# A change to a kernel

A Trainium2 kernel in Tile. Each change is traced through the code before it is run; then its result is given, and at the end why.

## The inputs

From the reference program:

~~~python
D_MODEL = 1024
BATCH = 1
SEQ = 512
DEPTH = 1
HEAD_DIM = 64
BLK = 128
RMS_EPS = 1e-6
NSA_HEADS = 8
NSA_KV_GROUPS = 2
NSA_CMP_LEN = 32
NSA_CMP_STRIDE = 16
NSA_CMP_HIDDEN = 256
NSA_SLC_LEN = 64
NSA_N_SEL = 16
NSA_WINDOW = 512
DIL_CONFIGS = ((128, 1), (512, 4), (2048, 16))
DIL_HEADS_PER_GROUP = 4
DIL_HEADS = DIL_HEADS_PER_GROUP * len(DIL_CONFIGS)
D_FF = ((8 * D_MODEL // 3 + 127) // 128) * 128
Q_NSA = NSA_HEADS * HEAD_DIM
KV_NSA = NSA_KV_GROUPS * HEAD_DIM
GATE_NSA = NSA_HEADS * 3
QKV_DIL = DIL_HEADS * HEAD_DIM
IN_DIM = Q_NSA + 6 * KV_NSA + GATE_NSA + 3 * QKV_DIL + 2 * D_MODEL
DIL_OUT = DIL_HEADS_PER_GROUP * HEAD_DIM
kernel_name = "hybrid_nsa_dilated_macaron_block"
_drawn_inputs = setup_inputs
def setup_inputs(seed: int = 0) -> dict:
    key = jax.random.key(seed)
    ks = iter(jax.random.split(key, 32))
    def w(shape, fan_in):
        return jax.random.normal(next(ks), (DEPTH,) + shape, jnp.float32) * fan_in ** -0.5
    def gain():
        return 1.0 + 0.01 * jax.random.normal(next(ks), (DEPTH, D_MODEL), jnp.float32)
    inp = {}
    inp["x"] = jax.random.normal(next(ks), (BATCH, SEQ, D_MODEL), jnp.float32)
    inp["ffn1_pre"] = gain()
    inp["ffn1_post"] = gain()
    inp["ffn1_w_gate"] = w((D_MODEL, D_FF), D_MODEL)
    inp["ffn1_w_up"] = w((D_MODEL, D_FF), D_MODEL)
    inp["ffn1_w_down"] = w((D_FF, D_MODEL), D_FF)
    inp["mix_pre"] = gain()
    inp["mix_post"] = gain()
    inp["w_in"] = w((D_MODEL, IN_DIM), D_MODEL)
    inp["nsa_pe_k"] = 0.1 * jax.random.normal(next(ks), (DEPTH, NSA_CMP_LEN, HEAD_DIM), jnp.float32)
    inp["nsa_w_ck1"] = w((NSA_CMP_LEN * HEAD_DIM, NSA_CMP_HIDDEN), NSA_CMP_LEN * HEAD_DIM)
    inp["nsa_w_ck2"] = w((NSA_CMP_HIDDEN, HEAD_DIM), NSA_CMP_HIDDEN)
    inp["nsa_pe_v"] = 0.1 * jax.random.normal(next(ks), (DEPTH, NSA_CMP_LEN, HEAD_DIM), jnp.float32)
    inp["nsa_w_cv1"] = w((NSA_CMP_LEN * HEAD_DIM, NSA_CMP_HIDDEN), NSA_CMP_LEN * HEAD_DIM)
    inp["nsa_w_cv2"] = w((NSA_CMP_HIDDEN, HEAD_DIM), NSA_CMP_HIDDEN)
    inp["w_nsa_o"] = w((Q_NSA, D_MODEL), Q_NSA)
    inp["w_dil_o"] = w((DIL_OUT, D_MODEL), DIL_OUT)
    inp["w_mix_out"] = w((D_MODEL, D_MODEL), D_MODEL)
    inp["ffn2_pre"] = gain()
    inp["ffn2_post"] = gain()
    inp["ffn2_w_gate"] = w((D_MODEL, D_FF), D_MODEL)
    inp["ffn2_w_up"] = w((D_MODEL, D_FF), D_MODEL)
    inp["ffn2_w_down"] = w((D_FF, D_MODEL), D_FF)
    return inp
def setup_inputs(seed=0):
    import zlib
    import numpy as np
    out = dict(_drawn_inputs(seed))
    spreads = {}
    factors = {'ffn1_pre': 6.258,
     'ffn1_post': 8.0,
     'mix_pre': 5.249,
     'mix_post': 47.695,
     'nsa_pe_k': 8.0,
     'ffn2_pre': 64.0,
     'ffn2_post': 64.0,
     'nsa_pe_v': 8.0}
    for name, (base, spread) in spreads.items():
        noise = np.random.default_rng([zlib.crc32(name.encode()), seed]).standard_normal(out[name].shape)
        drawn = base * np.exp(spread * noise) if base else spread * noise
        out[name] = __import__('jax').numpy.asarray(drawn.astype(out[name].dtype))
    for name, factor in factors.items():
        out[name] = (out[name] * factor).astype(out[name].dtype)
    return out
~~~

## The kernel

This version passes the check below. Parts that the changes do not touch are left out, as marked.

~~~python
from contextlib import ExitStack
import concourse.bass as bass
import concourse.tile as tile
from concourse import mybir
from concourse.masks import make_identity
F32 = mybir.dt.float32
F32R = mybir.dt.float32r
BF16 = mybir.dt.bfloat16
I32 = mybir.dt.int32
AF = mybir.ActivationFunctionType
OP = mybir.AluOpType
AX = mybir.AxisListType
PSUM = bass.MemoryType.PSUM
P = 128
D = 1024
# ... lines 16 to 60 left out
E_TAGS = ["Q"] * 4 + ["KA"] * 4 + ["KB"] * 4 + ["x"] * 8 + ["of"] * 2
LATER = 3
LATER_TAGS = ["KB"] * 4 + ["x"] * 4, ["KA"] * 2 + ["of"] * 2 + ["x"] * 4 + ["KB"] * 4 + ["x"] * 3 + ["SP"]
T_TAGS = ["SP"] * 11 + ["dm"]
# ... lines 65 to 70 left out
class Layer:
    def __init__(self, ctx, tc, a):
        self.tc, self.nc, self.a = tc, tc.nc, a
        self.pool = ctx.enter_context(tc.tile_pool(name="sb", bufs=1))
# ... lines 75 to 81 left out
        for tag, shape, bufs in (("mhalf", [P, 1], 1), ("mark", [P, 1], 1), ("gcol", [P, KT], 1), ("ssum", [P, NT], 1)):
# ... lines 83 to 98 left out
    def slot(self, tag, dt=F32, shape=(P, S)):
# ... lines 100 to 134 left out
    def split(self, dsthi, dstlo, src):
        self.last_cast = self.nc.scalar.copy(dsthi, src).ins
        self.last_sub = self.nc.vector.tensor_sub(dstlo, src, dsthi.bitcast(F32)).ins
    def wslots(self, src, tags):
        out = [], []
        for h in range(2):
            w = [self.slot(tags[2 * h + i], F32R).rearrange("p (k f) -> p k f", k=4) for i in range(2)]
            self.split(w[0], w[1], src[:, 4 * h:4 * h + 4])
# ... lines 143 to 147 left out
    def wsplit(self, src, shape):
        hi, lo = self.wpair(shape)
        self.split(hi, lo, src)
# ... lines 151 to 204 left out
    def new_xT(self, shift):
        self.xht, self.xlt = self.x_pair(shift)
        self.xh = [self.xht[:, k] for k in range(KT)]
        self.xl = [self.xlt[:, k] for k in range(KT)]
    def squares(self, t):
        return [self.meansq(x, S) for x in self.x[2 * t:2 * t + 2]]
    def norm_steps(self, t, pre, tags):
        nc = self.nc
        xn = self.sbt("tmp", [P, D], bufs=2)
        c = slice(t * P, (t + 1) * P)
        xh, xl = self.xht, self.xlt
        pt = {}
        def scale(h, r):
            hc = slice(h * S, (h + 1) * S)
# ... lines 219 to 225 left out
        def rest(h):
            ks = slice(4 * h, 4 * h + 4)
            nc.vector.tensor_sub(xl[:, ks, c], pt[h].rearrange("p (j c) -> p j c", j=4), xh[:, ks, c].bitcast(F32))
        return scale, transpose, cast, rest
    def norm_T(self, t, pre, tags, sq=None):
        r = self.rstd(sq or self.squares(t))
        scale, transpose, cast, rest = self.norm_steps(t, pre, tags)
        for h in range(2):
            scale(h, r)
        def transposes():
            for h in range(2):
                transpose(h)
                cast(h)
                rest(h)
        return transposes
    def down(self, acts, wload, nk, tail, tags, post, finish):
# ... lines 242 to 245 left out
        for d in range(2):
            banks = [self.bank(tag) for tag in ("TFSV", "TFSS")[d]]
            held = []
            def mm(t, k, w):
                c = slice(t * P, (t + 1) * P)
                hi, lo = acts[k]
                self.mm3(banks[t], hi[:, c], lo[:, c], w[0], w[1], k == 0, k == nk - 1, turn=True)
            for k0 in range(0, nk, 2):
                src = wload(d, k0)
                if d == 1 and k0 >= nk - tail:
                    for j in range(2):
                        w = [self.slot(tags.pop(0), F32R) for _ in range(2)]
                        with tc.issue_after(second[0]), tc.issue_after(second[1]):
                            self.split(w[0], w[1], src[:, j])
# ... lines 260 to 285 left out
    def ring_of(self, gu, wd, td, tiles, loaded):
        NP = NF // 2
        self.order = [((h, p, f), gu[h, p, f]) for p in range(NP) for f in range(2) for h in range(2)][loaded:]
        rows = [(name, k, w) for name, w in (("B11", wd[0, 0]), ("T2", td[0]), ("T3", td[3]), ("T1", td[2]), ("B21", wd[1, 0]),
# ... lines 290 to 316 left out
    def ffn(self, gu, wd, td, post, finish, xsrc, aside=None, opened=None):
        nc = self.nc
        NP = NF // 2
        later = LATER if opened else NP
# ... lines 321 to 325 left out
        def entry(src, slots=False):
            if slots:
                hi, lo = [], []
                for n in range(2):
                    w = [self.slot("SP", F32R) for _ in range(2)]
                    self.split(w[0], w[1], src[:, n * S:(n + 1) * S])
# ... lines 332 to 335 left out
        def mms(w, h, n, b, lo=0, hi=S):
            c = slice(lo, hi)
# ... lines 338 to 341 left out
        def weight_sums(p):
            put = nc.gpsimd.dma_start
            add = lambda dst, src: put(dst, src, accum_op=OP.add)
            part = lambda q, e, h: wd[e, h, :, q]
            new, one, two = p < NP, 0 <= p - 1 < NP, 0 <= p - 2
            if new:
                chains[p] = r = [self.slot("PT") for _ in range(2)]
                for e in range(2):
                    put(r[e], part(p, e, 1))
            if one:
                add(chains[p - 1][0], part(p - 1, 1, 1))
            if two:
                add(chains[p - 2][0], part(p - 2, 1, 0))
            if new:
                add(r[1], part(p, 0, 1))
                add(r[0], part(p, 0, 0))
# ... lines 358 to 361 left out
            if new:
                for e in range(2):
                    put(td[2 + e, :, p], r[e])
        e_tags, t_tags = list(E_TAGS), list(T_TAGS)
        row = opened["row"] if opened else None
# ... lines 367 to 373 left out
        def sums(p, ev, od):
            h = slice(0, 256), slice(256, 512)
            x, y = self.slot(X_TAGS[p] if opened else "CB" if p < KEEP else "PT"), self.slot("ring")
            nc.vector.tensor_sub(x[:, h[0]], ev[:, h[1]], od[:, h[1]])
            nc.vector.tensor_sub(x[:, h[1]], ev[:, h[0]], ev[:, h[1]])
            nc.vector.tensor_sub(ev[:, h[1]], x[:, h[0]], ev[:, h[0]])
            nc.vector.tensor_add(y[:, 0:256], od[:, h[0]], ev[:, h[1]])
            with self.tc.issue_after(self.last_refill):
                nc.sync.dma_start(self.odram[p], od)
                if opened or p < KEEP:
                    nc.sync.dma_start(self.sxdram[p], x)
                else:
                    kept[p] = x
                nc.sync.dma_start(self.ydram[p // 2][:, h[p % 2]], y[:, 0:256])
            E.append(ev)
            if opened:
                sums_behind(ev[:, 0:1], p + 1)
            else:
                self.after(f'pair{p}', ev[:, 0:1])
        def split_even(p):
            if p < later:
                hi, lo = [self.slot(e_tags.pop(0), F32R) for _ in range(2)]
                self.split(hi, lo, E[p])
                E[p] = hi, lo
        def sums_behind(src, n):
            mark = self.sbt("mark", [P, 1])
            behind = nc.gpsimd.tensor_copy(mark, src).ins
            with self.tc.issue_after(behind):
                for q in SUMS[n]:
                    weight_sums(q)
        banks = dict(opened["banks"]) if opened else {}
        if opened:
            tops = opened["tops"]
            sums_behind(row[:, 0:1], 0)
        else:
            ents = []
            self.ring_of(gu, wd, td, [self.raw_tile([2, D]) for _ in range(3)], 0)
            for f in range(2):
                for h in range(2):
                    w = entry(blk(0, h, f), len(ents) == 3)
                    self.refill(blk(0, h, f))
                    ents.append(w)
                    for n in range(2):
                        if h == 0:
                            banks[f, n] = self.bank("TTFS"[2 * f + n])
                        mms(w, h, n, banks[f, n], 0, 2 * P)
                    if len(ents) in (2, 3) and self.pending:
                        self.pending.pop(0)()
            self.spares()
            self.nps = 7
            for f in range(2):
                for h in range(2):
                    for n in range(2):
                        mms(ents[2 * f + h], h, n, banks[f, n], 2 * P, S)
        def entered(p, h, f):
            w = entry(blk(p, h, f))
            self.last_w = w[0][1]
            self.refill(blk(p, h, f))
            return w
        for p in range(PLAIN):
            acts = []
            for f in range(2):
                key = 2 * p + f
                if p:
                    ws = [None if (key, 0) in banks and h == 0 else entered(p, h, f) for h in range(2)]
                    bs = [banks[key, n] if (key, n) in banks else self.bank() for n in range(2)]
                    if f and not opened:
                        with self.tc.issue_after(self.last_sub):
                            rest()
                    for h in range(2):
                        for n in range(2):
                            if ws[h]:
                                mms(ws[h], h, n, bs[n])
                else:
                    bs = [banks[f, n] for n in range(2)]
                act = self.slot("W" if f else "ring")
                if p:
                    swiglu(self.rows_of(act), self.from_turn(bs[0]), self.from_turn(bs[1]), self.rows_of(row) if opened else None)
                elif opened:
                    swiglu(act, bs[0], bs[1], row)
                else:
                    swiglu(self.halves(act), self.halves_from_turn(bs[0]), self.halves_from_turn(bs[1]), None)
# ... lines 456 to 469 stand in the diff
                for j in range(4):
                    self.mm3(b[:, n * 256:(n + 1) * 256], w[0][n][:, j], w[1][n][:, j], tops[top][0](j), tops[top][1](j),
                             start and n == 0 and j == 0, False, True, True)
        def swiglu_half(dst, v, t):
            turned = [self.from_turn(v[:, n * 256:(n + 1) * 256]) for n in range(2)]
            swiglu(self.rows_of(dst[:, t]), *turned, self.rows_of(row[:, t]) if opened else None)
        state = {}
        def prep(p, name):
            st = state.setdefault(p, {})
            if name == "P1":
                src = blk(p, 0, 0)
            elif name == "P2":
                src = blk(p, 1, 0)
            elif name == "P6":
                s1, s2 = [self.sbt("tmp", [P, D], bufs=2) for _ in range(2)]
                nc.vector.tensor_add(s1, blk(p, 0, 1), blk(p, 1, 1))
                nc.vector.tensor_sub(s2, s1, blk(p, 0, 0))
                st["s"] = s1, s2
                src = s2
            elif name == "P5":
                src = st["s"][0]
            elif name == "P7":
                src = blk(p, 0, 1)
            elif name == "P4":
                src = blk(p, 1, 1)
            else:
                src = blk(p, 1, 0)
                nc.vector.tensor_sub(src, src, st["s"][1])
            st[name] = entry(src)
            if name == "P6":
                nc.vector.tensor_sub(blk(p, 0, 1), blk(p, 0, 0), blk(p, 0, 1))
                self.refill(blk(p, 0, 0))
            elif name in ("P7", "P4", "P3"):
                self.refill(src)
        def run(p, name):
            st = state[p]
            w = st.pop(name)
            bank, top = dict(P1="XB11", P2="YB21", P6="XT2", P5="ZT1", P7="XT3", P4="XT4", P3="ZB22")[name][0:1], \
                dict(P1="B11", P2="B21", P6="T2", P5="T1", P7="T3", P4="T4", P3="B22")[name]
            start = name in ("P1", "P2", "P5")
            if start:
                st[bank] = self.bank()
            with self.tc.issue_after(self.last_mm):
                if p == PLAIN and name == "P1":
                    for _ in range(RESET):
                        nc.tensor.matmul(st[bank][:, 0:256], self.last_w[:, 0], self.last_w[:, 2:4].rearrange("p k f -> p (k f)"), start=True, stop=True)
                product(w, top, st[bank], start)
        def finished(i, p, name):
            st = state[p]
            t0, t1 = slice(0, 256), slice(256, 512)
            if name in ("P1", "P6", "P7"):
                v = self.slot("V")
                nc.scalar.copy(v, st["X"])
                st[name + "c"] = v
            if name in ("P2", "P7") and "od" not in st:
                st["ev"] = self.slot(LATER_TAGS[0][p - later] if p >= later else "ring")
                st["od"] = self.slot("W")
            if name == "P2":
                v = st["P1c"]
                nc.vector.tensor_add(v, st["Y"], v)
                swiglu_half(st["ev"], v, t0)
            elif name == "P7":
                nc.vector.tensor_add(v, st["Z"], v)
                swiglu_half(st["od"], v, t1)
            elif name == "P4":
                swiglu_half(st["od"], st["X"], t0)
            elif name == "P3":
                v = st["P6c"]
                nc.vector.tensor_add(v, st["Z"], v)
                swiglu_half(st["ev"], v, t1)
                ev, od = st["ev"], st["od"]
                late.extend(((i + (5 if p == NP - 2 else 1), lambda: sums(p, ev, od)), (i + (5 if p == NP - 2 else 3), lambda: split_even(p))))
                del state[p]
        todo = [(PLAIN, "P1")]
        for p in range(PLAIN, NP):
            if p + 1 < NP:
                todo += [(p, n) for n in ("P2", "P6", "P5", "P7")] + [(p + 1, "P1"), (p, "P4"), (p, "P3")]
            else:
                todo += [(p, n) for n in ("P6", "P5", "P7", "P2", "P4", "P3")]
        done, first = 0, {}
        late = []
        def do_late(i):
            while late and late[0][0] <= i:
                with self.tc.issue_after(self.last_sub):
                    late.pop(0)[1]()
# ... lines 555 to 560 stand in the diff
            run(p, name)
            if p == NP - 1 and name in ("P4", "P3"):
                k0 = 2 * len(first)
                r = self.blocks_of.pop(("B11", k0))
                with self.tc.issue_after(self.last_sub):
                    first[k0] = self.wsplit(r.rearrange("p (k d) -> p k d", d=S), [2, S])
                self.refill(r)
            finished(i, p, name)
        do_late(len(todo) + 3)
        self.ffn_down(first, E, later, kept, wd, td, post, finish, xsrc, aside, opened)
    def xop(self, k, c):
        return [lambda j, v=v: v[k + j][:, c:c + 256] for v in (self.xh, self.xl)]
    def keep_sum(self, tags, parts):
        out = [], []
        for t in parts:
            w = [self.slot(tags.pop(0), F32R).rearrange("p (j c) -> p j c", j=2) for _ in range(2)]
            self.split(w[0], w[1], t)
            for o, v in zip(out, w):
                o.append(v)
        return [lambda j, v=v: v[j // 2][:, j % 2] for v in out]
    def token_sums(self, tags):
        nc = self.nc
        out = {}
        lo, hi = slice(0, 256), slice(256, 512)
        def diff(dst, a, b):
            part = lambda v, k: v[:, k[0]:k[0] + 4, k[1]].bitcast(F32)
            if isinstance(b, tuple):
                t = self.sbt("tmp", [P, 4, 256], bufs=2)
                nc.vector.tensor_sub(t, part(self.xlt, a), part(self.xlt, b))
                nc.vector.tensor_sub(dst, part(self.xht, a), part(self.xht, b))
            else:
                t = part(self.xlt, a)
                nc.vector.tensor_sub(dst, part(self.xht, a), b)
            nc.vector.tensor_add(dst, dst, t)
# ... lines 595 to 610 stand in the diff
        new = lambda: [self.slot("V").rearrange("p (j c) -> p j c", j=2) for _ in range(2)]
        def diff(k, c, b):
            t = new()
            for j in range(4):
                nc.vector.scalar_tensor_tensor(t[j // 2][:, j % 2], xt[k + j][:, c], g[:, k + j:k + j + 1], b(j),
                                               op0=OP.mult, op1=OP.subtract)
            return t
        def less(a, b):
            t = new()
            for j in range(4):
                nc.vector.tensor_sub(t[j // 2][:, j % 2], a(j), b(j))
            return t
        of = lambda t: lambda j: t[j // 2][:, j % 2]
        t1 = less(lambda j: xt[j][:, hi], lambda j: xt[j][:, lo])
        yield
        t3 = diff(4, hi, lambda j: xt[j][:, hi])
        yield
        out["T1"] = self.keep_sum(tags, t1)
        out["T3"] = self.keep_sum(tags, t3)
        yield
        t2 = diff(4, hi, of(t1))
        yield
        out["T2"] = self.keep_sum(tags, t2)
        out["T4"] = diff(4, lo, of(t2))
        yield
    def ffn_down(self, first, E, later, kept, wd, td, post, finish, xsrc, aside, opened):
        nc = self.nc
        NP = NF // 2
        tags = {n: list(v) for n, v in SPLIT_TAGS.items()}
        xh, xl = self.x_pair(0)
        parts = {"X": [], "O": [], "Y": []}
        srcs = [("X", i) for i in range(NP) if i not in kept] + [("O", i) for i in range(NP)] + [("Y", i) for i in range((NP + 1) // 2)]
        staged = {}
        def stage(n):
            for _ in range(n):
                if srcs:
                    nm, i = srcs.pop(0)
                    t = self.slot("SP")
                    d = {"X": self.sxdram, "O": self.odram, "Y": self.ydram}[nm][i]
                    c = slice(0, 256) if nm == "Y" and 2 * i + 1 == NP else slice(0, S)
                    nc.sync.dma_start(t[:, c], d[:, c])
                    staged[nm, i] = t, c
        def split_next(nm):
            i = len(parts[nm])
            if i == (NP if nm != "Y" else (NP + 1) // 2):
                return
            stage(min(2, (STAGED + 2 if opened else STAGED) - len(staged)))
            if nm == "X" and i < KT:
                hi, lo = xh[:, i], xl[:, i]
            else:
                hi, lo = [self.slot(tags[nm].pop(0), F32R) for _ in range(2)]
            if nm == "X" and i in kept:
                src, c = kept[i], slice(0, S)
            else:
                src, c = staged.pop((nm, i))
            self.split(hi[:, c], lo[:, c], src[:, c])
            parts[nm].append((hi, lo))
        ready = {}
        def product(a, wname, after, banks, start, stop, side=None, tail=0, keep=None, between=None, ahead=None):
            held = []
            def mm(t, k, w):
                hi, lo = a(k, t)
                self.mm3(banks[t], hi, lo, w[0], w[1], start and k == 0, stop and k == NP - 1, True, True)
            for k in range(NP):
                if (wname, k) not in ready:
                    r = self.blocks_of.pop((wname, k), None)
                    m = 2 if (wname, k) != ("T4", NP - 1) else 1
                    if r is None:
                        hi, lo = first.pop(k)
                        ws = [(hi[:, j], lo[:, j]) for j in range(m)]
                    else:
                        src = r[:, :m * S].rearrange("p (k d) -> p k d", d=S)
                        if keep and k + m > NP - tail:
                            ws = []
                            for j in range(m):
                                ws.append([self.slot(keep.pop(0), F32R) for _ in range(2)])
                                self.split(ws[j][0], ws[j][1], src[:, j])
                        else:
                            hi, lo = self.wsplit(src, [m, S])
                            ws = [(hi[:, j], lo[:, j]) for j in range(m)]
# ... lines 691 to 717 left out
        def halves_of(k0):
            for k in range(max(later, k0 + 2), min(k0 + 4, NP)):
                hi, lo = [self.slot(e_tags.pop(0), F32R) for _ in range(2)]
                self.split(hi, lo, E[k])
                E[k] = hi, lo
        a = [self.bank("F") for _ in range(2)]
        if opened:
# ... lines 725 to 753 left out
        product(half(E, 256), "T2", "T3", b, True, True, with_last({t: kept_u2(t) for t in range(2)}, sides[1]))
        c = [self.bank("T") for _ in range(2)]
        product(half(parts["X"], 256), "T3", "T1", c, True, False, with_last({t: added_u2(t) for t in range(2)}, sides[2]))
# ... lines 757 to 768 left out
        def square(t, y):
            return self.meansq(y, S, 2.0, scale=opened["cols"][:, t:t + 1] if opened else None)
        def factor(t, parts):
            r = self.rstd(parts, 2.0)
            if opened:
                nc.vector.tensor_mul(r, r, opened["rs"][:, t:t + 1])
# ... lines 775 to 818 left out
    def proj_T(self, src, bank=None, part=None, w=None):
# ... lines 820 to 823 left out
        c = slice(*(part or (0, S)))
        for k in range(KT):
            self.mm3(bank[:, c], w[0][k], w[1][k], self.xh[k][:, c], self.xl[k][:, c], k == 0, k == KT - 1, turn=part is None)
        return bank, w
    def k_parts(self, b, turned):
        nc = self.nc
        src, dst = (self.from_turn, self.rows_of) if turned else (lambda v: v, lambda v: v)
        top, bot = slice(0, 64), slice(64, 128)
# ... lines 832 to 842 left out
    def q_parts(self, b):
        nc = self.nc
        src, dst = self.from_turn, self.rows_of
        top, bot = slice(0, 64), slice(64, 128)
# ... lines 847 to 894 left out
    def blocks(self, which, kc):
# ... lines 896 to 904 left out
        for u in range(4):
            t = self.slot("PT", F32R).rearrange("p (j a m) -> p j a m", j=4, a=2)
            nc.gpsimd.memset(t[:, :, :, m:64].bitcast(F32), 0.0)
            self.split(t[:, :, 0, 0:m], t[:, :, 1, 0:m], gf[:, 4 * u:4 * u + 4].rearrange("p j g b -> p j (g b)"))
# ... lines 909 to 912 left out
    def hidden_early(self, which):
        r = self.raw(self.w_cmp(which)[:, 0:8], [8, 256])
        out = []
        for i in range(0, 8, 2):
            hi, lo = [self.slot("x", F32R).rearrange("p (j n) -> p j n", j=2) for _ in range(2)]
            self.split(hi, lo, r[:, i:i + 2])
# ... lines 919 to 951 left out
    def compressed(self, u1):
# ... lines 953 to 961 left out
        hi, lo = [v.rearrange("p (c b) -> p c b", b=32)[:, :, 0:NCMP] for v in hs]
        nc.scalar.mul(hi, src, 0.5)
        nc.vector.scalar_tensor_tensor(lo, src, 0.5, hi.bitcast(F32), op0=OP.mult, op1=OP.subtract)
        wh, wl = self.wpair([4, P])
        for which, w2 in enumerate((self.a["nsa_w_ck2"][0], self.a["nsa_w_cv2"][0])):
            r2 = self.sbt("w2", [P, 2, 64], bufs=2)
            nc.sync.dma_start(r2, w2.rearrange("(k p) n -> p k n", p=P))
            for i in range(2 - which):
                c = slice(2 * which, 2 * which + 2), slice(64 * i, 64 * i + 64)
                self.split(wh[:, c[0], c[1]], wl[:, c[0], c[1]], r2)
# ... lines 972 to 977 left out
        self.split(self.kcs[:, :, 0], self.kcs[:, :, 1], o.rearrange("p (g b) -> p g b", g=2))
# ... lines 979 to 982 left out
        for half, v in enumerate(self.vcs):
            nc.gpsimd.memset(v.bitcast(F32), 0.0)
            rows = slice(32 * half, 32 * half + 32)
            self.split(v[rows, 0:64], v[rows, 64:128], o[rows])
            far = slice(64 + 32 * half, 96 + 32 * half)
# ... lines 988 to 997 left out
    def v_nsa(self, ws, n=280):
# ... lines 999 to 1001 left out
        for t in range(NT):
            b = self.bank("FFTT"[t])
            for k in range(KT):
                w = ws[k // 3]
                c = slice(t * P, (t + 1) * P)
# ... lines 1007 to 1021 left out
    def cmp_pair(self, i, q):
# ... lines 1023 to 1050 left out
        self.split(both[0:64], both[64:128], tb[0:64])
# ... lines 1052 to 1054 left out
    def hb_scores(self, q, ka, kb, half, w):
        st = self.sbt("st", [P, 2, NT], bufs=4)
        pt = [self.slot("SP") for _ in range(3)]
        for n, ts in ((0, (3,)), (1, (2, 0)), (2, (1,))):
            b = self.bank("S")
            for t in ts:
                _, o = self.PLACE[t]
                ncol = (t + 1) * P
                self.scores(b[:, o:o + ncol], q, ka, kb, half, slice(t * P, (t + 1) * P), slice(0, ncol))
# ... lines 1064 to 1068 left out
    def hb_probs(self, st, pt, gate):
# ... lines 1070 to 1079 left out
        for kbs in ((0,), (1, 3), (2,)):
# ... lines 1081 to 1090 left out
            self.split(hi, lo, b[:, 0:ncols])
            for kk in kbs:
                _, o = self.TPLACE[kk]
                c = slice(o, o + (NT - kk) * P)
# ... lines 1095 to 1102 left out
    def fold(self, dst, half, top, bot):
        nc = self.nc
        rows = slice(64 * half, 64 * half + 64)
# ... lines 1106 to 1139 left out
        qs, cmps, ws, live = {}, {}, {}, {}
# ... lines 1141 to 1185 left out
    def table_sums(self, wd, td, b, step):
        put = self.nc.gpsimd.dma_start
        q = slice(b, min(b + 3, NF // 2))
# ... lines 1189 to 1219 left out
    def mix_token_sums(self, names):
        nc = self.nc
        lo, hi = slice(0, 256), slice(256, 512)
        part = lambda v, k, c: v[:, k:k + 4, c].bitcast(F32)
        new = lambda: self.wide().rearrange("p (j c) -> p j c", j=4)
        def keep(name, t):
            self.tops[name] = self.keep_sum(self.top_tags, [t[:, 0:2], t[:, 2:4]])
        if "T1" in names:
            self.top_tags = ["SP"] * 11 + ["V"] * 4 + ["x"]
            self.tops = dict(B11=self.xop(0, 0), B21=self.xop(4, 0), B22=self.xop(4, 256))
            t = self.t1 = new()
            s = new()
            with self.tc.issue_after(self.last_fold):
                nc.vector.tensor_sub(s, part(self.xlt, 0, hi), part(self.xlt, 0, lo))
                nc.vector.tensor_sub(t, part(self.xht, 0, hi), part(self.xht, 0, lo))
                nc.vector.tensor_add(t, t, s)
            keep("T1", t)
        if "T2" in names:
            self.t2 = new()
            nc.vector.tensor_sub(self.t2, self.t1, part(self.xht, 4, hi))
            nc.vector.tensor_sub(self.t2, self.t2, part(self.xlt, 4, hi))
            keep("T2", self.t2)
        if "T3" in names:
            t, s = new(), new()
            nc.vector.tensor_sub(t, part(self.xht, 4, hi), part(self.xht, 0, hi))
            nc.vector.tensor_sub(s, part(self.xlt, 4, hi), part(self.xlt, 0, hi))
            nc.vector.tensor_add(t, t, s)
            keep("T3", t)
        if "T4" in names:
            nc.vector.scalar_tensor_tensor(self.t2, self.t2, -1.0, part(self.xht, 4, lo), op0=OP.mult, op1=OP.subtract)
            nc.vector.tensor_sub(self.t2, self.t2, part(self.xlt, 4, lo))
            keep("T4", self.t2)
# ... lines 1252 to 1254 left out
    def lot_sums(self, m, step):
        put = self.nc.gpsimd.dma_start
        s1, s2, s4, s3 = [v[:, 2 * m:2 * m + 2] for v in self.ldram]
        part = lambda f, h: self.lot_pair(m, f, h)
        add = lambda dst, src: put(dst, src, accum_op=OP.add)
        if step == 0:
            put(s1, part(1, 0))
            put(s3, part(0, 0))
        elif step == 1:
            put(s2, part(0, 0))
            put(s4, part(0, 1))
        elif step == 3:
            add(s1, part(1, 1))
            add(s3, part(1, 0))
# ... lines 1269 to 1290 left out
    def lot_blocks(self, at, result):
        nc = self.nc
        lot = LOTS[at // 7]
        st, keys = {}, dict(P1=("X", "B11"), P2=("Y", "B21"), P6=("X", "T2"), P5=("Z", "T1"), P7=("X", "T3"), P4=("X", "T4"),
# ... lines 1295 to 1306 left out
        for n, name in enumerate(BLOCKS):
# ... lines 1308 to 1312 left out
            for m in range(2):
                c = slice(m * P, (m + 1) * P)
                for j in range(4):
                    self.mm3(st[key][:, m * 256:(m + 1) * 256], hi[:, j, c], lo[:, j, c], self.tops[top][0](j),
                             self.tops[top][1](j), start and m == 0 and j == 0, False, True, lot > 1)
# ... lines 1318 to 1338 left out
    def dil(self, fillers, early_gates):
# ... lines 1340 to 1372 left out
        def token_rows(g):
            made = {}
            def result(f, half, v, sign):
# ... lines 1376 to 1385 left out
                rows = slice(0, 64), slice(64, 128)
# ... lines 1387 to 1401 left out
            return lambda *v: late.append((done[0] + 1 + 1, lambda: behind(*v)))
# ... lines 1403 to 1411 left out
        def attend(g, j, half):
# ... lines 1413 to 1416 left out
            for half in (half,):
# ... lines 1418 to 1420 left out
                if g == 0:
                    for ts in ((1, 2), (3, 0)):
# ... lines 1423 to 1425 left out
                        for n, t in enumerate(ts):
                            lo = max(0, t - 1) * P
                            ncol = (t + 1) * P - lo
                            o = slice(n * 256, n * 256 + ncol)
                            self.scores(b[:, o], q[half], ka[half], kb, half, slice(t * P, (t + 1) * P), slice(lo, lo + ncol))
# ... lines 1431 to 1434 left out
                else:
                    pt = self.slot("x" if (g == 1 and hh < 3) else ("CB" if (g, hh) == (2, 3) else "CP"))
                    b = self.bank("S")
                    for t in range(NT):
                        o = slice(t * P, (t + 1) * P)
                        self.scores(b[:, o], q[half], ka[half], kb, half, o, o)
                    for t in range(NT):
                        o = slice(t * P, (t + 1) * P)
# ... lines 1443 to 1450 left out
        done = [0]
        late = []
        def blocks(n):
            for _ in range(n):
                next(lots[done[0] // 7])
                done[0] += 1
                while late and (late[0][0] <= done[0] or done[0] == 7 * len(LOTS)):
                    late.pop(0)[1]()
# ... lines 1459 to 1464 left out
        for j in range(2):
# ... lines 1466 to 1468 left out
            if j == 0:
                for name in ("T1", "T2", "T4", "T3"):
                    with self.tc.issue_after(self.k_last) if name in ("T4", "T3") else ExitStack():
# ... lines 1472 to 1517 left out
        def keep(b, g, t):
            v = self.slot(vtags[4 * g + t], F32R).rearrange("p (n h d) -> p n h d", n=4, h=2)
            src = b.rearrange("p (n d) -> p n d", n=4)
            copied = nc.scalar.copy(v[:, :, 0], src).ins
            self.kept = copied, nc.vector.tensor_sub(v[:, :, 1], src, v[:, :, 0].bitcast(F32)).ins
            return v
# ... lines 1524 to 1526 left out
        for t in range(NT):
            b = self.bank("FFVS"[t])
            c = slice(t * P, (t + 1) * P)
# ... lines 1530 to 1533 left out
            vt[0].append(keep(b[:, 0:256], 0, t))
# ... lines 1535 to 1548 left out
        for g in (1, 2):
            vt.append([keep(banks[t][:, 256 * g - 256:256 * g], g, t) for t in range(NT)])
        def value(g, t, hh):
            return vt[g][t][:, hh].rearrange("p h d -> p (h d)")
        def transposed(g, hh):
            pr = probs[g][hh]
            out = []
            if g:
# ... lines 1557 to 1559 left out
                for m in range(2):
                    both = self.slot("SP", F32R).rearrange("p (t x q) -> p t x q", t=2, x=2)
                    self.split(both[:, :, 0], both[:, :, 1], b[:, m * 256:(m + 1) * 256].rearrange("p (t q) -> p t q", t=2))
                    out.append(both)
                return out
            for kbs in ((0, 2), (1, 3)):
                b = self.bank("T")
                o, places = 0, []
                for kk in kbs:
# ... lines 1569 to 1572 left out
                    places.append((kk, slice(kk * P, (kk + len(qts)) * P), slice(o, o + len(qts) * P)))
                    o += len(qts) * P
                hi, lo = self.slot("SP", F32R), self.slot("SP", F32R)
                self.split(hi[:, 0:o], lo[:, 0:o], b[:, 0:o])
                out.extend((kk, qc, hi[:, c], lo[:, c]) for kk, qc, c in places)
            return out
        def values(g, hh, pieces, acc):
# ... lines 1580 to 1587 left out
            for m, both in enumerate(pieces):
                out = self.bank("S")
                for n in range(2):
                    c = slice(n * 256, (n + 1) * 256)
# ... lines 1592 to 1600 left out
        for n, of in enumerate(self.oh):
            hi, lo = self.slot("x", F32R), self.slot("SP", F32R)
            with self.tc.issue_after(kept[0]), self.tc.issue_after(kept[1]):
                self.split(hi, lo, of)
# ... lines 1605 to 1609 left out
        for n in range(len(items) + 1):
# ... lines 1611 to 1628 left out
            if half == 1:
                hi, lo = [self.slot("W" if j == 0 else "CP", F32R) for _ in range(2)]
                self.split(hi, lo, of)
                self.dh.append(hi)
                self.dl.append(lo)
    def after(self, name, src=None):
# ... lines 1635 to 1643 left out
    def mixer(self, post, finish, sums):
# ... lines 1645 to 1661 left out
        NP = NF // 2
# ... lines 1663 to 1683 left out
        def pieces():
# ... lines 1685 to 1687 left out
            for d in range(EARLY):
# ... lines 1689 to 1691 left out
                c = slice((d % 2) * P, (d % 2 + 1) * P)
# ... lines 1693 to 1712 left out
        for d in range(KT):
# ... lines 1714 to 1719 left out
            if d >= EARLY:
                c = slice((d % 2) * P, (d % 2 + 1) * P)
                for k in range(4):
                    self.mm3(b1, w[0][:, k, c], w[1][:, k, c], self.oh[k], self.ol[k], k == 0, k == 3, turn=True)
            c = slice((d % 4) * P, (d % 4 + 1) * P)
# ... lines 1725 to 1733 left out
            self.split(hi, lo, g1)
# ... lines 1735 to 1750 left out
    def opening(self, gu, wd, td):
# ... lines 1752 to 1772 left out
        third = self.raw_tile([2, D])
        for t in range(2):
            rows(t)
            self.refill(third[:, t])
# ... lines 1777 to 1783 left out
        with self.tc.manual_schedule(engines={ET.Activation, ET.DVE, ET.PE}):
# ... lines 1785 to 1788 left out
            for k in range(KT):
# ... lines 1790 to 1805 left out
                for i, (l, r) in enumerate(((hi, xh[k]), (hi, xl[k]), (lo, xh[k]))):
                    for b in range(4):
                        c = slice(b * P, (b + 1) * P)
# ... lines 1809 to 1812 left out
            tops = {}
            sums = self.scaled_sums(list(T_TAGS), xt, gcol, tops)
# ... lines 1815 to 1819 left out
            w = self.wsplit(third[:, 0], [D])
            self.refill(third[:, 0])
# ... lines 1822 to 1833 left out
            for n in range(2):
                for k in range(4):
                    c = slice((4 * n + k) * P, (4 * n + k + 1) * P)
# ... lines 1837 to 1843 left out
        return dict(banks=dict(zip(keys, banks)), row=row, rs=rs, cols=cols, tops=tops)
    def run(self, out):
# ... lines 1846 to 1848 left out
        NP = NF // 2
# ... lines 1850 to 1853 left out
        opened = self.opening(a["gu1"], a["d1"], td[0])
# ... lines 1855 to 1866 left out
        self.ffn(a["gu1"], a["d1"], td[0],
                 *boundary(a["ffn1_post"][0], a["mix_pre"][0], self.xdram, AFTER_FFN), a["x"][0], self.distances, opened)
# ... lines 1869 to 1916 left out
~~~

## The check

Each version is built for the chip and then run in the instruction-level simulator with its race detector on. The run must end, and the outputs must be finite and agree with the reference within bounds. A version can fail by a data race, a semaphore race, a deadlock, NaN or inf, wrong values, a read of memory that it has not written, or a refusal by the build. The simulator fills memory that was never written with NaN and refuses most reads of bytes that still belong to an earlier tile. Tile gives a tile its slot at its first write; tiles of one tag take their slots in the order in which the code first writes them, while other ready work may be reordered; a deadlock over slots is found when the kernel is built.

## Change 1, to the kernel above

~~~diff
--- before.py
+++ after.py
@@ -456,14 +456,17 @@
                 acts.append(act)
             sums(p, *acts)
             if p == 0 and not opened:
-                tops, t4, rest = self.token_sums(t_tags)
+                tops, t4, rest, third = self.token_sums(t_tags)
                 tops["T4"] = [t4]
             split_even(p)
         t4 = tops["T4"]
-        for m in range(len(t4)):
-            n = 4 // len(t4)
-            c = slice(m * n, m * n + n), slice(256, 512)
-            self.split(self.xht[:, c[0], c[1]], self.xlt[:, c[0], c[1]], t4[m])
+        def fourth():
+            for m in range(len(t4)):
+                n = 4 // len(t4)
+                c = slice(m * n, m * n + n), slice(256, 512)
+                self.split(self.xht[:, c[0], c[1]], self.xlt[:, c[0], c[1]], t4[m])
+        if opened:
+            fourth()
         tops.update(T4=self.xop(0, 256), B11=self.xop(0, 0), B21=self.xop(4, 0), B22=self.xop(4, 256))
         def product(w, top, b, start):
             for n in range(2):
@@ -555,6 +558,9 @@
         for i, (p, name) in enumerate(todo):
             while done < len(todo) and done <= i + AHEAD:
                 with self.tc.issue_after(self.last_sub) if done else ExitStack():
+                    if done == 2 and not opened:
+                        third()
+                        fourth()
                     prep(*todo[done])
                 done += 1
             do_late(i)
@@ -595,16 +601,19 @@
         def keep(name, t):
             out[name] = self.keep_sum(tags, [t[:, 0:2], t[:, 2:4]])
         new = lambda: self.sbt("tmp", [P, 4, 256], bufs=2)
-        t3 = new()
-        diff(t3, (4, hi), (0, hi))
-        keep("T3", t3)
         t1 = new()
         diff(t1, (0, hi), (0, lo))
         keep("T1", t1)
         t2 = new()
         diff(t2, (4, hi), t1)
         keep("T2", t2)
-        return out, t2, lambda: diff(t2, (4, lo), t2)
+        def third():
+            t3, part = new(), lambda v, k: v[:, k:k + 4, hi].bitcast(F32)
+            nc.vector.tensor_sub(t3, part(self.xht, 4), part(self.xht, 0))
+            nc.vector.tensor_add(t3, t3, part(self.xlt, 4))
+            nc.vector.tensor_sub(t3, t3, part(self.xlt, 0))
+            keep("T3", t3)
+        return out, t2, lambda: diff(t2, (4, lo), t2), third
     def scaled_sums(self, tags, xt, g, out):
         nc = self.nc
         lo, hi = slice(0, 256), slice(256, 512)
~~~

### Trace

1. The diff, hunk by hunk.
   - Hunk 1 (`ffn`): `token_sums` now returns a fourth value, `third`. The split of T4 into `self.xht/xlt[:, 0:4, 256:512]` becomes `fourth()`, called at once only when `opened`.
   - Hunk 2 (todo loop): when `done == 2 and not opened`, `third()` then `fourth()` run before `prep(*todo[2])`, inside `issue_after(self.last_sub)`.
   - Hunk 3 (`token_sums`): the T3 block moves from the front into `third()`, and its arithmetic is respelled. Touched: tag `tmp` (bufs=2), tags `SP` and `dm` through `t_tags`, and the dict `out`.

2. Names and call paths. `tops, t4, rest, third = self.token_sums(t_tags)` sits under `if p == 0 and not opened`, and the new calls are under `not opened`, so `third` is bound whenever it is read. The return line gives four values. With `opened`, `fourth()` runs in the same place with the same `t4`. `fourth` closes over `t4 = tops["T4"]`, bound just above it. The later `tops.update(T4=self.xop(0, 256), ...)` replaces the dict entry, not the local list. No printed line rebinds `t4` afterwards.

3. Does T3 reach the dict that `product` reads? `keep` writes `out[name]`, and `out` is the object returned as `tops`. `product` reads `tops[top]` when `run` is traced. The call happens once: `done` starts at 0, rises by one, and `done == 2` holds for exactly one pass.
   The value of `AHEAD` is in a left-out line. With `AHEAD` at least 2 the call comes at i = 0, before any `run`; with 1, at i = 1, after run P1; with 0, at i = 2, after P1 and P2.
   The todo order is P1 (PLAIN), P2, P6, P5, P7, next P1, P4, P3. The first T3 use is P7 at index 4 and the first T4 use is P4 at index 6. P1 and P2 use B11 and B21, P6 uses T2, P5 uses T1. Every case writes T3 and T4 before their first use.

4. Is x still whole when `third` reads it? It reads `part(self.xht, 4)`, `part(self.xht, 0)` and the two lows at columns 256 to 512. The only printed overwrite of `[:, 0:4, 256:512]` within this stretch is `fourth()`, traced directly after `third()`. Tile records the write after read: the ACT copy into `xht` waits for the DVE reads of `xht`, and the low write follows its own reads.
   Matmuls of the plain loop also read those columns through `mms`. They are traced earlier, so `fourth` waits for them too. In the window that opened up, P1 and P2 read `xop(0, 0)` and `xop(4, 0)`, columns 0 to 256, which `fourth` leaves alone. B22 reads k = 4..7, also untouched. That ordering holds.

5. Is `t2` final when `fourth` reads it? T2 is split from `t2` by `keep("T2", t2)`. Then `rest()`, run in the plain loop for p >= 1 and f = 1, does `diff(t2, (4, lo), t2)`: high minus t2, plus low. It reads k = 4..7 at `lo`, which nobody changes. This whole plain loop is traced before the todo loop, so `fourth` still splits the updated value. PLAIN is not printed, but the number of `rest` calls is unaltered.

6. The `tmp` tag, two slots. In `token_sums` the first writes now go as follows.
   - `diff(t1, ...)` takes the tuple branch: helper `t` is written first (slot A), then `t1` (slot B). `t` ends at the add.
   - `t2` takes the non-tuple branch, needs no helper, and goes into A.
   - `t1` ends after `keep("T1")` and the subtraction into `t2`, both traced, so B frees.
   - `t2` stays in A through the plain loop, as it did before, and now on to `fourth`.

   Question: does another pair of `tmp` tiles come between? `prep` of P1 and P2 goes `src = blk(...)` then `entry(src)`; only P6 takes two `tmp` tiles, and it is todo[2], traced after `fourth()`. `third` takes one tile, `t3`, with its lows applied in place and no helper, so A = `t2`, B = `t3`. Had the old tuple `diff` been kept here, a third tile would have been needed; the respelling avoids it.
   Then `s1` and `s2` wait for `t3`'s split and `fourth`'s split, all earlier work. The body of `swiglu` is left out; its calls in the plain loop already coexisted with a live `t2`. No printed line makes a slot cycle.

7. The `SP`/`dm` tags. `T_TAGS` is 11 `SP` and one `dm`. Each `keep_sum` pops 2 parts x 2 = 4. Now T1 takes SP 1-4, T2 takes SP 5-8, T3 takes SP 9-11 plus `dm`: 12 pops, the list exactly consumed. Previously the third consumer was T2, now T3; shapes from `self.slot` are the same.
   Between T2 and T3 the printed non-opened path asks for no `SP`: `entry(..., True)` is used only for the fourth opening block, `E_TAGS` holds Q, KA, KB, x and of, and `stage` in `ffn_down` comes later. `stage` waits for releases by T1, T2 and T3 matmuls that precede it, so slot requests point backwards. The bufs of `SP` are in a left-out line, but simultaneous tiles do not rise.

8. Ordering edges and a possible hang. `issue_after(self.last_sub)` is evaluated before the body, so its instruction is the last subtraction of the P2 prep. DVE instructions of `third` and `fourth` queue behind it, and so do those of prep P6. The splits inside move `self.last_sub` forward; the context keeps the old one, so no self edge forms.
   `fourth`'s DVE subtraction follows an ACT copy that waits for plain-loop matmuls. Those need weight splits and bank evacuations traced earlier. The RESET matmuls read `self.last_w`; `third` and `fourth` take no `wpair` tile, so they add nothing to its lifetime. Does P1 on TensorE wait for `fourth`? Its columns are disjoint, and even an overly broad dependency would only point P1 before or after it in trace order. No cycle shows.

9. Operand legality. `part(...)` is `[P, 4, 256]`, viewed as F32; `t3` is `[P, 4, 256]`. All three instructions are VectorE SBUF to SBUF, starting at partition 0, so the different-quadrant hang of the Trainium skill's VectorE page cannot arise. In-place `tensor_add(t3, t3, ...)` has output and input exactly coincident, which is elementwise; the two-port overlap warning concerns partial overlap, and that page gives `tensor_tensor` no two-port mode. The skill also says a same-engine read after write needs a semaphore; Tile derives it from the tracked accesses to `t3`.

10. Numbers. Old T3 was (h4 - h0) + (l4 - l0); new is ((h4 - h0) + l4) - l0. Signs agree, and the difference is a few fp32 roundings. `hi` is `slice(256, 512)` in the enclosing scope and `third` does not rebind it. The lambda after the comma in `t3, part = new(), lambda v, k: ...` parses as the second tuple member.

11. Weighing. The riskiest new access is `third`'s late read of x k = 0..3, columns 256 to 512, which `fourth` destroys; it closes because `third()` is traced directly before `fourth()`, and the first users are P7 and P4. Next is the longer hold on `tmp`, closed because P6's pair is requested only after both. What remains is hidden scheduling: `AHEAD`, `SP` bufs and `entry`'s tail. No fault follows from the printed lines; the forecast is a pass.

Verdict before the run: it passes the check (chance of passing: 87 in 100).

### Result

The version passed the check.

## Why change 1 passed

A near version deadlocked:

~~~text
DeadlockException: Deadlock detected!
Tile CP_s_12272 (needed by I-12273, InstDMACopy from kernel.py::190) is waiting for a slot of tag 'CP' of pool 'sb' (bufs=2); all of that tag's slots are held by CP_s_9242, CP_s_9244.
Tile tmp_t_9545 (needed by I-9547, InstTensorTensor from kernel.py::489) is waiting for a slot of tag 'tmp' of pool 'sb' (bufs=2); all of that tag's slots are held by tmp_t_9374, tmp_t_9544.
If the tiles on a line above must be live at the same time, raise bufs= for their tag or give some of them another tag.
  line 1919, in kernel: with tile.TileContext(nc) as tc:
~~~

From that version to this one:

~~~diff
--- before.py
+++ after.py
@@ -551,5 +551,5 @@
                 todo += [(p, n) for n in ("P6", "P5", "P7", "P2", "P4", "P3")]
         done, first = 0, {}
-        late = [] if opened else [(0, third), (1, fourth)]
+        late = []
         def do_late(i):
             while late and late[0][0] <= i:
@@ -559,4 +559,7 @@
             while done < len(todo) and done <= i + AHEAD:
                 with self.tc.issue_after(self.last_sub) if done else ExitStack():
+                    if done == 2 and not opened:
+                        third()
+                        fourth()
                     prep(*todo[done])
                 done += 1
~~~

The break could most easily come at tag `tmp`, which has two slots. `t2` holds one from `token_sums` until `fourth()` splits it, while P6's `prep` asks for two more tiles, `s1, s2`. The guard `if done == 2 and not opened:` traces `third()` and `fourth()` ahead of `prep(*todo[2])`, which is P6. The `t2` reads therefore stand before the first writes of `s1` and `s2`, and both slots can come free.

`third()` also needs only `t3`. It adds `xlt` directly instead of taking the helper tile of `diff`'s tuple branch, so it fits beside `t2`.

The near version put the calls in `late`, and `do_late(i)` runs after the prep loop. The stuck I-9547, an InstTensorTensor on `tmp_t_9545`, is `nc.vector.tensor_sub(s2, s1, ...)`: counted from the hunk headers, that call stands on line 489, which the message names. `tmp_t_9544` is then `s1` and `tmp_t_9374` is `t2`. `s2` waits for `t2`, which only `fourth` releases. `fourth` was traced later, under `issue_after(self.last_sub)`, behind work that itself needs `s2` or a `tmp` slot after it. The `CP` line is likely a consequence.

The rule comes from Tile's slot order and the message: a tile's release must not depend on a request for its slot, or on work behind that request, when no other slot of the tag can come free. The run of the passing version shows no such cycle.

On a chip. No chip run of this version is shown, and a pass in the simulator leaves that open.

The trace in hindsight. Step 6 decided it: it placed `t2` and `t3` in the two `tmp` slots and saw that `s1` and `s2` are requested only after `fourth()`. Step 11 ranked that hold second, behind the read of `xht`, although the near run failed on the hold.

Recounted: T1, T2 and T3 pop 4 tags each, 12 in all, matching 11 `SP` plus one `dm`; P7 is todo[4] and P4 is todo[6].

Steps 3, 7 and 8 leaned on left-out lines: the value of `AHEAD`, the `SP` bufs and the tail of `entry`. The pass settles the build-time slot doubts and the doubt about rounding. The value of `AHEAD` stays unprinted; the near deadlock makes 0 unlikely, since P6 would then be prepared after `fourth`.

To carry over. When work that ends a long-held tile is deferred into a later loop, check that its last read does not stand behind the first write of a tile that needs its slot. Count helper tiles too against the tag's `bufs`.
